# A change to a kernel

A Trainium2 kernel in Tile. Each change is traced through the code before it is run; then its result is given, and at the end why.

## The inputs

From the reference program:

~~~python
D_MODEL = 1024
BATCH = 1
SEQ = 4096
DEPTH = 1
CHUNK = 64
D_MIX = D_MODEL
SB_WIDTH = D_MIX // 2
SB_HEADS = 8
SB_HEAD_DIM = SB_WIDTH // SB_HEADS
SB_QBLOCK = 128
ML_WIDTH = D_MIX - SB_WIDTH
ML_HEADS = 4
ML_HEAD_DIM = ML_WIDTH // ML_HEADS
CONV_K = 4
N_IN = 4 * SB_WIDTH + 5 * ML_WIDTH + 2 * ML_HEADS
EPS = 1e-6
GATE_SCALE = 0.1
kernel_name = "hymba_stickbreaking_mlstm_block"
_drawn_inputs = setup_inputs
def setup_inputs(seed: int = 0) -> dict:
    key = jax.random.key(seed)
    ks = jax.random.split(key, 12)
    x = jax.random.normal(ks[0], (BATCH, SEQ, D_MODEL), jnp.float32)
    norm_g = 1.0 + 0.01 * jax.random.normal(ks[1], (DEPTH, D_MODEL), jnp.float32)
    col_scale = jnp.concatenate([jnp.ones((N_IN - 2 * ML_HEADS,), jnp.float32),
                                 jnp.full((2 * ML_HEADS,), GATE_SCALE, jnp.float32)])
    w_in = jax.random.normal(ks[2], (DEPTH, D_MODEL, N_IN), jnp.float32) * (D_MODEL ** -0.5) * col_scale
    b_igate = 0.1 * jax.random.normal(ks[3], (DEPTH, ML_HEADS), jnp.float32)
    b_fgate = (jnp.linspace(3.0, 6.0, ML_HEADS, dtype=jnp.float32)[None, :]
               + 0.01 * jax.random.normal(ks[4], (DEPTH, ML_HEADS), jnp.float32))
    conv_w = jax.random.normal(ks[5], (DEPTH, CONV_K, 2 * ML_WIDTH), jnp.float32) * (CONV_K ** -0.5)
    conv_b = 0.01 * jax.random.normal(ks[6], (DEPTH, 2 * ML_WIDTH), jnp.float32)
    head_norm_g = 1.0 + 0.01 * jax.random.normal(ks[7], (DEPTH, ML_WIDTH), jnp.float32)
    w_out = jax.random.normal(ks[8], (DEPTH, D_MIX, D_MODEL), jnp.float32) * (D_MIX ** -0.5)
    final_norm_g = 1.0 + 0.01 * jax.random.normal(ks[9], (D_MODEL,), jnp.float32)
    return {"x": x, "norm_g": norm_g, "w_in": w_in, "b_igate": b_igate, "b_fgate": b_fgate,
            "conv_w": conv_w, "conv_b": conv_b, "head_norm_g": head_norm_g,
            "w_out": w_out, "final_norm_g": final_norm_g}
def setup_inputs(seed=0):
    import zlib
    import numpy as np
    out = dict(_drawn_inputs(seed))
    spreads = {}
    factors = {'norm_g': 6.009,
     'b_igate': 200.0,
     'conv_b': 27.427,
     'head_norm_g': 200.0,
     'final_norm_g': 185.208}
    for name, (base, spread) in spreads.items():
        noise = np.random.default_rng([zlib.crc32(name.encode()), seed]).standard_normal(out[name].shape)
        drawn = base * np.exp(spread * noise) if base else spread * noise
        out[name] = __import__('jax').numpy.asarray(drawn.astype(out[name].dtype))
    for name, factor in factors.items():
        out[name] = (out[name] * factor).astype(out[name].dtype)
    return out
~~~

## The kernel

This version passes the check below. Parts that the changes do not touch are left out, as marked.

~~~python
from collections import defaultdict
from contextlib import ExitStack
import concourse.bass as bass
import concourse.tile as tile
from concourse import mybir
from concourse._compat import with_exitstack
from concourse.masks import make_identity
F32 = mybir.dt.float32
F32R = mybir.dt.float32r
F16 = mybir.dt.float16
I32 = mybir.dt.int32
AF = mybir.ActivationFunctionType
# ... lines 13 to 29 left out
T_SLOTS = 12
# ... lines 31 to 60 left out
def dense_pass(ctx, tc, x2, norm_g, win_k, wout_k, fn_g, out2, scr_u, scr_m, dram):
    nc = tc.nc
    V, G, A, PE, SP = nc.vector, nc.gpsimd, nc.scalar, nc.tensor, nc.sync
# ... lines 64 to 80 left out
    V.tensor_scalar(out=gk, in0=gp, scalar1=1.0 / SU, scalar2=None, op0=ALU.mult)
# ... lines 82 to 110 left out
    G.iota(kpos, pattern=[[1, 512]], base=0, channel_multiplier=0, allow_small_or_imprecise_dtypes=True)
    qp0 = pl.tile([128, 1], F32, name="d_qp0")
    G.iota(qp0, pattern=[[0, 1]], base=0, channel_multiplier=1, allow_small_or_imprecise_dtypes=True)
# ... lines 114 to 127 left out
    with tc.For_i(0, SB_H // 2, 1) as pair:
        for odd in range(2):
# ... lines 130 to 132 left out
            with tc.For_i(0, NT, 1) as qb:
# ... lines 134 to 137 left out
                for kb in range(NB - 1, -1, -1):
                    PE.matmul(zps, qT, kT[:, kb * 512:(kb + 1) * 512], start=True, stop=True)
                    A.activation(out=bb, in_=zps, func=AF.Sigmoid, scale=-(SB_D ** -0.5))
                    A.activation(out=ss, in_=zps, func=AF.Sigmoid, scale=SB_D ** -0.5)
# ... lines 142 to 179 left out
        G.tensor_scalar(out=s1, in0=s1, scalar1=1.0 / DM, scalar2=EPS, op0=ALU.mult, op1=ALU.add)
        G.tensor_tensor(out=s1, in0=s1, in1=mh, op=ALU.pow)
        V.scalar_tensor_tensor(out=xt, in0=xt, scalar=s1, in1=fg, op0=ALU.mult, op1=ALU.mult)
        SP.dma_start(out=out2[bass.ds(i * 128, 128), :], in_=xt)
@with_exitstack
def main_pass(ctx, tc, x2, norm_g, win, win_k, b_ig, b_fg, conv_w, conv_b, hn_g, wout_k, fn_g,
              out2, scr_u, scr_m, scr_w, scr_M, scr_E, flag):
    nc = tc.nc
    V, G, A, PE, SP = nc.vector, nc.gpsimd, nc.scalar, nc.tensor, nc.sync
    const = ctx.enter_context(tc.tile_pool(name="const", bufs=1))
    wp = ctx.enter_context(tc.tile_pool(name="wp", bufs=1))
# ... lines 191 to 195 left out
    def ps_tile(tag, shape):
        nb = {"pj": 2, "zu": 3, "at": 1, "o": 2}[tag]
        return pp.tile(shape, F32, tag=tag, name="ps_" + tag, bufs=nb)
    PH = {"kl0": (2560, 1), "kl1": (2560, 1), "v": (2112, 5), "z": (2048, 4), "yx": (2048, 1),
          "bP": (2048, 2), "sA": (2048, 4), "ATh": (2048, 2), "ATl": (2048, 2), "O": (2048, 1),
# ... lines 201 to 204 left out
    def at(g, phase=None, fn=None):
        if phase is None:
            g, phase = g
        acts[g, phase].append(fn)
# ... lines 209 to 229 left out
    def split(h, l, src, eng_l=None):
        A.activation(out=h, in_=src, func=AF.Copy)
        (eng_l or V).tensor_tensor(out=l, in0=src, in1=h.bitcast(F32), op=ALU.subtract)
# ... lines 233 to 235 left out
    class Prep:
        def __init__(self, sid, pieces=None):
            self.sid, self.pieces = sid, pieces
        def top(self):
            m = sm.tile([128, 24], F32, tag="wm", name="wm")
            n = 0
            for r, _, _, _ in self.pieces:
                V.tensor_reduce(out=m[:, n:n + r.shape[1]], in_=r, op=ALU.max, axis=AX.X, apply_absolute_value=True)
                n += r.shape[1]
            mk = m[:, 0:n].rearrange("p (a k) -> p a k", k=KT)
            V.tensor_tensor(out=mk, in0=mk, in1=CT[:, 64:72].unsqueeze(1).to_broadcast([128, n // KT, KT]), op=ALU.mult)
            mx = sm.tile([128, 1], F32, tag="wx", name="wx")
            V.tensor_reduce(out=mx, in_=m[:, 0:n], op=ALU.max, axis=AX.X, apply_absolute_value=True)
            self.mb = sm.tile([128, 128], F32, tag="wmb", name="wmb")
            V.tensor_copy(out=self.mb, in_=mx[:, 0:1].to_broadcast([128, 128]))
        def scale(self):
            ps = ps_tile("zu", [128, 128])
            PE.transpose(ps, self.mb, idf)
            mx = sm.tile([128, 1], F32, tag="wx", name="wx")
            V.tensor_reduce(out=mx, in_=ps, op=ALU.max, axis=AX.X)
            V.tensor_scalar(out=mx, in0=mx, scalar1=1e-30, scalar2=1.0 / W_TOP, op0=ALU.max, op1=ALU.mult)
            V.reciprocal(out=SC[:, self.sid, 0:1], in_=mx)
            V.tensor_scalar(out=SC[:, self.sid, 1:2], in0=mx, scalar1=1.0 / SU, scalar2=None, op0=ALU.mult)
            self.gs = sm.tile([128, KT], F32, tag="wgs", name="wgs")
            V.tensor_scalar(out=self.gs, in0=CT[:, 64:72], scalar1=SC[:, self.sid, 0:1], scalar2=None, op0=ALU.mult)
        def split(self, engines):
            for (r, k0, h, l), e in zip(self.pieces, engines):
                self.mult(r, k0, e)
                A.activation(out=h, in_=r, func=AF.Copy)
                e.tensor_tensor(out=l, in0=r, in1=h, op=ALU.subtract)
        def mult(self, r, k0, e):
            kk, c = r.shape[1], r.shape[2]
            e.tensor_tensor(out=r, in0=r, in1=self.gs[:, k0:k0 + kk].unsqueeze(2).to_broadcast([128, kk, c]), op=ALU.mult)
        def mults(self):
            for r, k0, _, _ in self.pieces:
                self.mult(r, k0, G)
        def highs(self, dsts):
            self.pieces = [(r, k0) + tuple(d()) for (r, k0, _, _), d in zip(self.pieces, dsts)]
# ... lines 274 to 288 left out
    def w_raw(box, rawap):
# ... lines 290 to 292 left out
        box.append(r)
    def w_move(sid, c0, when, dsts):
        prep = Prep(sid)
        raws = [[] for _ in dsts]
        steps = (lambda: prep.top(), lambda: prep.scale(), lambda: prep.mults(), lambda: prep.highs(dsts), lambda: prep.lows())
# ... lines 298 to 301 left out
        at((when[0][0], "post"), fn=begin)
        for w, fn in zip(when[1:], steps):
            at(w, fn=fn)
    def w_first(sid, dst, c0, tag, eng_l=G):
        pieces = []
        for j in range(2):
            r = ph_tile(tag, [128, 4, 128])
            SP.dma_start(out=r, in_=win_k[:, 4 * j:4 * j + 4, c0:c0 + 128])
            pieces.append((r, 4 * j, dst[:, 0, 4 * j:4 * j + 4, :], dst[:, 1, 4 * j:4 * j + 4, :]))
# ... lines 311 to 325 left out
        (eng_l or V).tensor_tensor(out=u[:, 1], in0=src, in1=u[:, 0], op=ALU.subtract)
        u_store(p)
    def x_in(p):
        t = us[p] = stage()
        SP.dma_start(out=t, in_=x2[p * 128:(p + 1) * 128, :])
    rnorm = {}
    def u_stats(p):
        t = us[p]
        ss = rnorm[p] = sm.tile([128, 1], F32, tag="ss", name="ss")
        ss2 = sm.tile([128, 2], F32, tag="ss2", name="ss2")
        for half in range(2):
            A.activation(out=ph_tile("yx", [128, 512]), in_=t[:, half * 512:(half + 1) * 512], func=AF.Square, scale=DM ** -0.5 / SU,
                         accum_out=ss2[:, half:half + 1])
        G.tensor_scalar(out=ss, in0=ss2[:, 0:1], scalar1=ss2[:, 1:2], scalar2=EPS / SU ** 2, op0=ALU.add, op1=ALU.add)
        G.tensor_tensor(out=ss, in0=ss, in1=mhalf[:, 0:1], op=ALU.pow)
    def u_scale(p):
        t = us[p]
        V.tensor_scalar(out=t, in0=t, scalar1=rnorm.pop(p), scalar2=None, op0=ALU.mult)
    ggrid = []
    def grid_consts():
        one = ph_tile("yx", [128, 32])
        gs = const.tile([128, 4, 32], F32R, name="gs")
        V.tensor_reduce(out=one, in_=idf.rearrange("p (a j) -> p j a", a=4), op=ALU.add, axis=AX.X)
        for a in range(4):
            V.tensor_copy(out=gs[:, a, :], in_=one)
        ggrid.append(gs)
# ... lines 352 to 358 left out
    def grid_stats(p):
        t = us[p].rearrange("p (k b i) -> p k b i", k=KT, b=4)
        ss4 = sm.tile([128, 4], F32, tag="ss4", name="ss4")
        for b in range(4):
            A.activation(out=ph_tile("yx", [128, KT, 32]), in_=t[:, :, b, :], func=AF.Square, scale=DM ** -0.5 / SU,
                         accum_out=ss4[:, b:b + 1])
        sq = gq4[p] = sm.tile([128, 2, 4], F32R, tag="sq", name="sq")
        G.tensor_copy(out=sq[:, 0, :], in_=ss4)
        G.tensor_tensor(out=sq[:, 1, :], in0=ss4, in1=sq[:, 0, :].bitcast(F32), op=ALU.subtract)
    def grid_sum(p):
        ps = ps_tile("zu", [128, 2, 4])
# ... lines 370 to 372 left out
        V.tensor_reduce(out=r4, in_=ps.rearrange("p e b -> p b e"), op=ALU.add, axis=AX.X)
        G.tensor_scalar(out=r4, in0=r4, scalar1=EPS / SU ** 2, scalar2=None, op0=ALU.add)
        G.tensor_tensor(out=r4, in0=r4, in1=mhalf, op=ALU.pow)
# ... lines 376 to 388 left out
    def u_T(p, half):
        t, u = us[p], u_of(p)
        ks = slice(4 * half, 4 * half + 4)
        ps = ps_tile("zu", [128, 4, 128])
# ... lines 393 to 396 left out
        V.tensor_tensor(out=u[:, 1, ks, :], in0=ps, in1=u[:, 0, ks, :], op=ALU.subtract)
# ... lines 398 to 401 left out
    def t_quantum(g, wt, B, finish):
        run(g, "pre")
        ps = ps_tile("pj", [128, 512])
# ... lines 405 to 412 left out
        run(g, "post")
    def n_mm(ps, p, w, c0, n, first, last, passes=None):
# ... lines 415 to 421 left out
    def sb_nat(sw, Q, i):
        ps = ps_tile("pj", [128, 512])
# ... lines 424 to 441 left out
    def sb_scales(s):
        for pair in range(2):
            q, k = (inv(WTS[s, f"{n}{pair}"]) for n in "qk")
            for j, f in enumerate((1.0, -1.0)):
                V.tensor_scalar(out=SX[:, s, pair, j:j + 1], in0=q, scalar1=f * SB_D ** -0.5 / S_QKV ** 2, scalar2=k,
                                op0=ALU.mult, op1=ALU.mult)
    def sb_zscales(s):
        for pair in range(2):
            V.tensor_scalar(out=SX[:, s, pair, 2:3], in0=inv(WTS[s, f"z{pair}"]), scalar1=1.0 / (S_QKV * S_A),
                            scalar2=inv(WNS[s]), op0=ALU.mult, op1=ALU.mult)
    def sb_carry(pair):
        G.tensor_copy(out=kh[:, 2 * pair:2 * pair + 2, 0:128], in_=kh[:, 2 * pair:2 * pair + 2, 512:640])
        G.tensor_copy(out=kl[pair][:, :, 0:128], in_=kl[pair][:, :, 512:640])
    def fin_z(sid, key, tag):
        def f(ps):
            t = ph_tile(tag, [128, 512])
            A.activation(out=t, in_=ps, func=AF.Sigmoid, scale=inv(sid))
            if key[0] == "sb":
                c = ph_tile("zc", [128, 512])
                A.activation(out=c, in_=ps, func=AF.Copy, scale=SX[:, key[1] // NB, key[2], 2:3])
# ... lines 462 to 466 left out
    def fin_q(pair):
        def f(ps):
            a, b = 2 * pair, 2 * pair + 1
            lo, hi = slice(0, 64), slice(64, 128)
            A.activation(out=qs[lo, a, :], in_=ps[lo], func=AF.Copy, scale=S_QKV)
            A.activation(out=qs[hi, b, :], in_=ps[hi], func=AF.Copy, scale=S_QKV)
# ... lines 473 to 476 left out
    def fin_k(pair):
        def f(ps):
            a, b = 2 * pair, 2 * pair + 1
            lo, hi = slice(0, 64), slice(64, 128)
            for d, e, h in ((lo, lo, a), (hi, hi, b), (hi, lo, a), (lo, hi, b)):
                A.activation(out=kh[d, h, 128:640], in_=ps[e], func=AF.Copy, scale=S_QKV)
# ... lines 483 to 486 left out
    def fin_v(s, p, ps, scale=S_QKV, gate_scale=None):
        t = ph_tile("v", [128, 4, 128], F16)
        src = ps[:, 0:256].rearrange("p (h d) -> p h d", h=4)
        A.activation(out=t[:, :, 0:64], in_=src, func=AF.Copy, scale=scale)
        V.scalar_tensor_tensor(out=t[:, :, 64:128], in0=src, scalar=scale, in1=t[:, :, 0:64],
# ... lines 492 to 495 left out
    def s1(s, B, u):
        head, half = divmod(u, 2)
        pair, odd = divmod(head, 2)
        z = ps_tile("zu", [128, 2, 256])
# ... lines 500 to 503 left out
        b = ph_tile("bP", [128, 2, 256])
        sg = ph_tile("sA", [128, 2, 256])
        A.activation(out=b, in_=z, func=AF.Sigmoid, scale=SX[:, s, pair, 1:2])
        A.activation(out=sg, in_=z, func=AF.Sigmoid, scale=SX[:, s, pair, 0:1])
# ... lines 508 to 515 left out
        V.tensor_tensor_scan(out=bf, data0=bf, data1=D1[:, ::-1], initial=1.0, op0=ALU.mult, op1=ALU.max)
        G.tensor_tensor(out=sg[:, :, 0:255], in0=sg[:, :, 0:255], in1=b[:, :, 1:256], op=ALU.mult)
# ... lines 518 to 521 left out
    def s2(B, u):
# ... lines 523 to 525 left out
        ps = ps_tile("at", [128, 4, 128])
# ... lines 527 to 532 left out
        h = ph_tile("ATh", [128, 4, 128], F16)
        l = ph_tile("ATl", [128, 4, 128], F16)
        A.activation(out=h[:, i:, :], in_=ps[:, i:, :], func=AF.Copy, scale=S_A)
        V.scalar_tensor_tensor(out=l[:, i:, :], in0=ps[:, i:, :], scalar=S_A, in1=h[:, i:, :], op0=ALU.mult, op1=ALU.subtract)
        ust[B, u] = (h, l)
    otile = {}
    def av(s, head, blocks, first=False):
        o = otile[head]
        for (p, q, t, n) in blocks:
            if p < s * NT:
                continue
            q0 = q * 128
            PE.matmul(o[:, q0:q0 + 128 * n], vt[p][:, head, :], t, start=first, stop=False, skip_group_check=True)
# ... lines 546 to 556 left out
    def s3b(s, B, u):
        head, half = divmod(u, 2)
        if half == 0:
            hl = ust.pop((B, u))
            otile[head] = ps_tile("o", [128, 512])
# ... lines 562 to 571 left out
    def s_flush(B):
        sg = lastd.pop("d")
        ps = ps_tile("at", [128, 4, 128])
        PE.transpose(ps[:, 0, :], sg[:, 1, 128:256], idf)
        h = ph_tile("ATh", [128, 4, 128], F16)
        l = ph_tile("ATl", [128, 4, 128], F16)
        A.activation(out=h[:, 0, :], in_=ps[:, 0, :], func=AF.Copy, scale=S_A)
        V.scalar_tensor_tensor(out=l[:, 0, :], in0=ps[:, 0, :], scalar=S_A, in1=h[:, 0, :], op0=ALU.mult, op1=ALU.subtract)
# ... lines 580 to 591 left out
        V.tensor_tensor(out=t[d], in0=o[d], in1=t[d], op=ALU.add)
# ... lines 593 to 600 left out
    def gate_T(b, which):
        ps = ps_tile("zu", [4, 512])
# ... lines 603 to 612 left out
    def gate_e(b):
        A.activation(out=gt["fa"], in_=gt["fa"], func=AF.Exp, scale=-1.0)
# ... lines 615 to 619 left out
        V.tensor_tensor(out=fm, in0=fm, in1=fa, op=ALU.subtract)
# ... lines 621 to 626 left out
        V.tensor_tensor(out=a, in0=ir, in1=bb, op=ALU.subtract)
# ... lines 628 to 639 left out
        V.tensor_tensor(out=v3(R[0:4]), in0=mp[:, 4 * b:4 * b + 4].unsqueeze(2).to_broadcast([4, 4, 128]), in1=v3(M), op=ALU.subtract)
        V.tensor_tensor(out=v3(R[32:36]), in0=v3(a), in1=v3(M)[:, :, 127:128].to_broadcast([4, 4, 128]), op=ALU.subtract)
        V.scalar_tensor_tensor(out=R[64:68], in0=bb, scalar=-1.0, in1=M, op0=ALU.mult, op1=ALU.subtract)
# ... lines 643 to 646 left out
    def gate_cols(b):
        ps = ps_tile("zu", [128, 4, 128])
# ... lines 649 to 651 left out
        V.tensor_copy(out=COLS[:, 4 * b:4 * b + 4, :, :], in_=src[:, :, 1:4, 0:4])
    ys, mD, mE, mK, mC, mH, mvt = {}, {}, {}, {}, {}, {}, {}
    def fin_conv(sid, s, b, hh, isk):
        grp = (4 if isk else 0) + 2 * s + hh
        hl = halo[:, 2 * hh + isk, :]
        def f(ps):
# ... lines 658 to 662 left out
            A.activation(out=raw[:, 3:515], in_=ps, func=AF.Copy, scale=inv(sid))
            A.activation(out=y, in_=raw[:, 3:515], func=AF.Identity, scale=CT[:, 24 + grp:25 + grp], bias=CT[:, 32 + grp:33 + grp])
# ... lines 665 to 670 left out
    def fin_vo(sw, p, ps):
# ... lines 672 to 674 left out
        A.activation(out=t[:, 0:260].rearrange("p (h e) -> p h e", h=2)[:, :, 0:128],
                     in_=ps[:, 0:256].rearrange("p (h e) -> p h e", h=2), func=AF.Copy, scale=inv(WNS[sw]))
        A.activation(out=t[:, 260:516], in_=ps[:, 256:512], func=AF.Sigmoid, scale=inv(WBS[sw]))
# ... lines 678 to 680 left out
    def ml_load(s, b):
        for hh in range(2):
            h = 2 * s + hh
            mD[hh] = ph_tile("bP", [128, 4, 128])
            mE[hh] = ph_tile("sA", [128, 4, 128])
# ... lines 686 to 692 left out
        V.tensor_tensor(out=D, in0=D, in1=col(b, 2, h).to_broadcast([128, 4, 128]), op=ALU.subtract)
        G.affine_select(out=D, in_=D, pattern=[[0, 4], [1, 128]], base=0, channel_multiplier=-1,
                        compare_op=ALU.is_ge, fill=1e30)
    def ml_exp(hh):
        A.activation(out=mD[hh], in_=mD[hh], func=AF.Exp, scale=-1.0)
    def m1(s, b, hh):
        h = 2 * s + hh
        yq, yk = ys[hh, 0], ys[hh, 1]
        sc = ps_tile("zu", [128, 4, 128])
        kt = ps_tile("at", [128, 4, 128])
# ... lines 703 to 706 left out
        V.tensor_tensor(out=mD[hh], in0=sc, in1=mD[hh], op=ALU.mult)
        kw = ph_tile("ATh", [128, 4, 128])
        V.tensor_tensor(out=kw, in0=kt, in1=col(b, 0, h).to_broadcast([128, 4, 128]), op=ALU.mult)
# ... lines 710 to 712 left out
        V.tensor_copy(out=dec[hh], in_=mE[hh][:, :, 127])
        V.tensor_tensor(out=e, in0=e, in1=ys[hh, 0], op=ALU.mult)
    dec = [const.tile([128, 4], F32, name=f"dec{i}") for i in range(2)]
    def m2(s, b, hh, p0):
# ... lines 717 to 722 left out
        for half, tag in ((0, "o"), (1, "zu")):
            ps = ps_tile(tag, [128, 2, 130])
            for j in range(2):
                c = 2 * half + j
                PE.matmul(ps[:, j, :], mK[hh][:, c, :], vaug(p0 + c, hh), start=True, stop=True)
            for j in range(2):
                c = 2 * half + j
                V.scalar_tensor_tensor(out=C[:, c + 1, :], in0=C[:, c, :], scalar=dec[hh][:, c:c + 1], in1=ps[:, j, :],
                                       op0=ALU.mult, op1=ALU.add)
    def m3(s, b, hh, p0):
        h = 2 * s + hh
        H = ph_tile("ATl", [128, 4, 128])
        dn = sm.tile([128, 4], F32, tag="dn", name="dn")
        bs = sm.tile([128, 4, 6], F32, tag="bs", name="bs")
        mv = sm.tile([128, 4, 2], F32, tag="mv", name="mv")
        qe = mE[hh]
        tiles = []
        for half in range(2):
            ps = ps_tile("zu", [128, 2, 130])
            for j in range(2):
                c = 2 * half + j
                PE.matmul(ps[:, j, :], mD[hh][:, c, :], vaug(p0 + c, hh), start=True, stop=False)
                PE.matmul(ps[:, j, :], qe[:, c, :], mC[hh][:, c, :], start=False, stop=True)
            tiles.append(ps)
            A.activation(out=dn[:, 2 * half:2 * half + 2], in_=ps[:, :, 128], func=AF.Abs)
        V.tensor_tensor(out=dn, in0=dn, in1=COLS[:, 4 * b:4 * b + 4, 1, h], op=ALU.max)
        V.reciprocal(out=dn, in_=dn)
        for c in range(4):
            V.scalar_tensor_tensor(out=H[:, c, :], in0=tiles[c // 2][:, c % 2, 0:128], scalar=dn[:, c:c + 1],
                                   in1=mvt[p0 + c][:, 260 + hh * 128:388 + hh * 128], op0=ALU.mult, op1=ALU.mult)
        for c in range(4):
            V.bn_stats(out=bs[:, c, :], in_=H[:, c, :])
            V.bn_aggr(out=mv[:, c, :], in_=bs[:, c, :])
        rs = sm.tile([128, 4], F32, tag="rs", name="rs")
        G.tensor_scalar(out=rs, in0=mv[:, :, 1], scalar1=EPS, scalar2=None, op0=ALU.add)
        G.tensor_tensor(out=rs, in0=rs, in1=mhalf, op=ALU.pow)
        mH[hh] = (H, mv, rs)
    def m3b(hh):
        H, mv, rs = mH[hh]
        for c in range(4):
            V.tensor_scalar(out=H[:, c, :], in0=H[:, c, :], scalar1=mv[:, c, 0:1], scalar2=rs[:, c:c + 1],
                            op0=ALU.subtract, op1=ALU.mult)
    def m4(s, b, hh):
        h = 2 * s + hh
        H = mH[hh][0]
        ps = ps_tile("at", [128, 4, 128])
        for c in range(4):
            PE.transpose(ps[:, c, :], H[:, c, :], idf)
        z = zs.pop(("ml", hh))
        V.scalar_tensor_tensor(out=z, in0=ps.rearrange("p c l -> p (c l)"), scalar=CT[:, 96 + h:97 + h], in1=z,
                               op0=ALU.mult, op1=ALU.mult)
        mix_store(z, b, 4 + h)
    WT, WN, WB = {}, {}, {}
    WTS, WNS, WBS = {}, {}, {}
    def sb_cols(s):
        return {"z0": C_SBZ + 256 * s, "z1": C_SBZ + 256 * s + 128, "q0": C_SBQ + 256 * s, "q1": C_SBQ + 256 * s + 128,
                "k0": C_SBK + 256 * s, "k1": C_SBK + 256 * s + 128}
    def ml_cols(s):
        return {"z0": C_MZ + 256 * s, "z1": C_MZ + 256 * s + 128, "q0": C_MQ + 256 * s, "q1": C_MQ + 256 * s + 128,
                "k0": C_MK + 256 * s, "k1": C_MK + 256 * s + 128}
    ORD = ["z0", "z1", "q0", "k0", "q1", "k1"]
    ORD2 = ["q0", "k0", "q1", "k1", "z0", "z1"]
    def sb_g(B):
        return SB_SLOTS * B
    def ml_g(B):
        return SB_TOTAL + ML_SLOTS * B
    c_g = SB_TOTAL + ML_TOTAL
    def blk_g(Q):
        return sb_g(Q) if Q < 2 * NB else ml_g(Q - 2 * NB)
    for B in range(2 * NB):
        s = B // NB
        for u in range(8):
            g = sb_g(B) + 5 + u
            at(g, "pre", lambda s=s, B=B, u=u: s1(s, B, u))
            at(g, "mid", lambda B=B, u=u: s1b(B, u))
            at(g + 2, "pre", lambda B=B, u=u: s2(B, u))
            at(g + 3, "pre", lambda s=s, B=B, u=u: s3(s, B, u))
            at(g + 3, "mid", lambda s=s, B=B, u=u: s3b(s, B, u))
        nxt = (B + 1) % NB != 0
        for pair in range(2):
            g = sb_g(B) + 8 + 4 * pair
            if nxt:
# ... lines 805 to 812 stand in the diff
    at(g + 3, "pre", lambda: s_flush2(2 * NB - 1))
    for p in range(4, 128 + 4):
        Q, i = divmod(p, 4)
        gq = blk_g(Q - 1)
        if p < NT:
            if Q == 1:
                at(gq + i, "pre", lambda p=p: x_in(p))
                at(gq + 1 + i, "pre", lambda p=p: (u_stats(p), u_scale(p)))
                gu = gq + i + 3
                at(gu, "pre", lambda p=p: u_T(p, 0))
                at(gu, "mid", lambda p=p: u_T(p, 1))
                at(gu, "post", lambda p=p: u_store(p))
            else:
                at(gq + i - 2, "pre", lambda p=p: x_grid(p))
                at(gq + i, "pre", lambda p=p: grid_stats(p))
                at(gq + i + 1, "mid", lambda p=p: grid_sum(p))
                at(gq + i + 2, "pre", lambda p=p: grid_scale(p))
                gu = gq + i + 2
                at(gu, "mid", lambda p=p: grid_T(p))
                at(gu + 1, "mid", lambda p=p: u_split(p, V if p % 2 else G))
        elif p < 128:
            at(gq + 1 + i, "pre", lambda p=p: u_load(p))
    for b in range(NB):
        g = sb_g(NB + b)
        at(g, "pre", lambda b=b: gate_T(b, 0))
        at(g + 1, "pre", lambda b=b: gate_T(b, 1))
        at(g + 2, "mid", lambda b=b: gate_e(b))
        at(g + 4, "pre", lambda b=b: gate_ln(b))
        at(g + 4, "mid", lambda: G.memset(R, 0.0))
        at(g + 5, "pre", lambda b=b: gate_rows(b))
        at(g + 6, "pre", lambda b=b: gate_max(b))
        at(g + 7, "mid", lambda b=b: gate_args(b))
        at(g + 10, "mid", lambda b=b: gate_exp(b))
        at(g + 11, "pre", lambda b=b: gate_cols(b))
    for B in range(2 * NB):
        s, b = divmod(B, NB)
        g = ml_g(B)
        p0 = 4 * (2 * NB + B)
        at(g + 5, "post", lambda s=s, b=b: ml_load(s, b))
        for hh in range(2):
            at(g + 6 + hh, "post", lambda s=s, b=b, hh=hh: ml_prep(s, b, hh))
            at(g + 7 + hh, "mid", lambda hh=hh: ml_exp(hh))
            at(g + 7 + hh, "mid", lambda hh=hh: m_qe(hh))
            at(g + 8 + hh, "post", lambda s=s, b=b, hh=hh: m1(s, b, hh))
            at(g + 10 + hh, "pre", lambda s=s, b=b, hh=hh, p0=p0: m2(s, b, hh, p0))
            at(g + 11 + hh, "mid", lambda s=s, b=b, hh=hh, p0=p0: m3(s, b, hh, p0))
            at(g + 12 + hh, "mid", lambda hh=hh: m3b(hh))
            at(g + 14 + hh, "pre", lambda s=s, b=b, hh=hh: m4(s, b, hh))
    def dst_T(key):
        def f():
            WT[key] = wt_tile()
            return WT[key][:, 0], WT[key][:, 1]
        return f
    def dst_N(store, sw, tag, i):
        def f():
            if sw not in store:
                store[sw] = wn_tile(tag)
            return [store[sw][:, j, :, 128 * i:128 * i + 128] for j in range(2)]
        return f
    for name in ORD:
        WTS[0, name] = new_sid()
    WNS[0] = new_sid()
    def steps(g, *offs):
        return [(g + o, ph) for o, ph in offs]
    for sw in range(1, 4):
        cols = sb_cols(sw) if sw < 2 else ml_cols(sw - 2)
        sb = sw < 3
        for i, name in enumerate(ORD):
            gi = blk_g(NB * sw - 7 + i)
            WTS[sw, name] = new_sid()
            if sb:
                when = steps(gi, (0, "pre"), (1, "pre"), (2, "mid"), (2, "post"), (6, "pre"), (6, "post"))
            else:
                when = steps(gi, (4, "pre"), (5, "mid"), (6, "mid"), (6, "post"), (8, "pre"), (8, "post"))
            w_move(WTS[sw, name], cols[name], when, [dst_T((sw, name))])
        gi = blk_g(NB * sw - 1)
        nx = gi + (SB_SLOTS if sb else ML_SLOTS)
        c0 = C_SBV + 256 * sw if sw < 2 else C_MV + 256 * (sw - 2)
        WNS[sw] = new_sid()
        w_move(WNS[sw], c0, steps(gi, (-1, "pre"), (1, "pre"), (2, "mid"), (2, "post"), (4, "mid"), (4, "post")),
               [dst_N(WN, sw, "wna", i) for i in range(2)])
        if sw > 1:
# ... lines 895 to 897 left out
            lo = (4, "post") if sw == 2 else (2, "mid")
            w_move(WBS[sw], c0, steps(nx, (-2, "pre"), (-1, "mid"), (0, "mid"), (0, "post"), hi, lo),
# ... lines 900 to 902 left out
    def total_top(src, n, top, out_scale, out_back, back):
        ps = ps_tile("zu", [128, 8])
        PE.matmul(ps[:, 0:n], ones, src, start=True, stop=True)
        mx = sm.tile([128, 1], F32, tag="wx", name="wx")
        V.tensor_reduce(out=mx, in_=ps[:, 0:n], op=ALU.max, axis=AX.X)
        V.tensor_scalar(out=mx, in0=mx, scalar1=1e-30, scalar2=1.0 / top, op0=ALU.max, op1=ALU.mult)
        V.reciprocal(out=out_scale, in_=mx)
        V.tensor_scalar(out=out_back, in0=mx, scalar1=back, scalar2=None, op0=ALU.mult)
    def wo_top(i):
        box = []
        def ld():
            r = stage()
            SP.dma_start(out=r, in_=wout_k[:, i, :])
            box.append(r)
        at(g3 + 2 * i, "pre", ld)
        at(g3 + 2 * i + 1, "mid", lambda: V.tensor_reduce(out=wom[:, i:i + 1], in_=box.pop(), op=ALU.max, axis=AX.X,
# ... lines 919 to 922 left out
    TW = []
    def tw_alloc():
        for _ in range(3):
            TW.append([wp.tile([128, 4, 512], F16, tag="wT", name="wT", bufs=T_SLOTS) for _ in range(2)])
        t = wp.tile([128, 2, 4, 512], F16, tag="wna", name="wna", bufs=2)
        TW.append([t[:, 0], t[:, 1]])
    at(g3 + 17, "post", tw_alloc)
    def wo_build(j, g):
        w, ops, tmp = [], {}, {}
        def ld():
            for k in (j, 4 + j):
                r = stage()
                SP.dma_start(out=r, in_=wout_k[:, k, :])
                w.append(r)
        def scale(i):
            A.activation(out=w[i], in_=w[i], func=AF.Copy, scale=SO[:, 0:1])
            ops.update({0: w[0][:, 0:512]} if i == 0 else {2: w[1][:, 0:512], 4: w[1][:, 512:1024]})
# ... lines 940 to 972 left out
        at(g + 3, "pre", lambda: scale(0))
        at(g + 4, "pre", lambda: scale(1))
        at(g + 5, "post", lambda: combine(0))
# ... lines 976 to 979 left out
        for o, gw in (((0, 2), (6, "post")), ((4, 1), (7, "mid")), ((3, 5), (8, "pre")), ((6,), (8, "mid"))):
# ... lines 981 to 984 left out
    def tw_load(o):
# ... lines 986 to 988 left out
        TW.append(t)
# ... lines 990 to 1003 left out
    def m_load(p):
        mt[p] = []
        for i in (2 * p, 2 * p + 1):
# ... lines 1007 to 1011 left out
            for j in range(2):
                t = ph_tile("zv"[p % 2], [128, 4, 128])
                SP.dma_start(out=t, in_=scr_m[i, :, 4 * j:4 * j + 4, :])
                mt[p].append(t)
# ... lines 1016 to 1025 left out
    def m_scale(p, js):
        for j in js:
            A.activation(out=mt[p][j], in_=mt[p][j], func=AF.Copy, scale=un[p][:, 4:5])
    def m_combine(p):
# ... lines 1030 to 1033 left out
        else:
            s1, s3, s2, s4 = (ph_tile("sA", [128, 4, 128]) for _ in range(4))
        G.tensor_tensor(out=s1, in0=a21, in1=a22, op=ALU.add)
        G.tensor_tensor(out=s2, in0=s1, in1=a11, op=ALU.subtract)
        G.tensor_tensor(out=s4, in0=a12, in1=s2, op=ALU.subtract)
        G.tensor_tensor(out=s3, in0=a11, in1=a21, op=ALU.subtract)
# ... lines 1040 to 1057 left out
        V.scalar_tensor_tensor(out=t, in0=ps, scalar=un[p][:, 5:6], in1=t, op0=ALU.mult, op1=ALU.add)
    def c_square(p, i, half):
# ... lines 1060 to 1062 left out
        A.activation(out=ph_tile("kl0", [128, 512]), in_=xt[t][:, half * 512:(half + 1) * 512], func=AF.Square, scale=DM ** -0.5,
# ... lines 1064 to 1067 left out
    def c_step(p, o):
        if o == 0:
            cps[p] = [ps_tile(tag, [128, 512]) for tag in ("pj", "o", "zu")]
# ... lines 1071 to 1095 left out
        G.tensor_scalar(out=ss, in0=ss2[:, 0:1], scalar1=ss2[:, 1:2], scalar2=EPS, op0=ALU.add, op1=ALU.add)
        G.tensor_tensor(out=ss, in0=ss, in1=mhalf[:, 0:1], op=ALU.pow)
# ... lines 1098 to 1102 left out
            V.scalar_tensor_tensor(out=hsl, in0=hsl, scalar=ss, in1=fng[half], op0=ALU.mult, op1=ALU.mult)
            if i == NT - 1:
                SP.dma_start(out=out2[i * 128:(i + 1) * 128, half * 512:(half + 1) * 512], in_=hsl)
        if i < NT - 1:
            SP.dma_start(out=out2[i * 128:(i + 1) * 128, :], in_=t)
    seq = []
    for p in range(NP):
        seq += [(p, 0), (p - 1, 6)] if p else [(p, 0)]
        seq += [(p, o) for o in ((1, 2, 3, 4, 5) if p < NP - 1 else (1, 3, 2, 5, 4, 6))]
    where = {po: n for n, po in enumerate(seq)}
    def atp(t, fn):
        at(c_g + t // 2, "mid" if t % 2 else "pre", fn)
    for p in range(NP):
        t0 = where[p, 0]
        for i in (2 * p, 2 * p + 1):
            atp(t0 - 5, lambda i=i: x_load(i))
        atp(t0 - 15, lambda p=p: m_load(p))
        atp(t0 - 12, lambda p=p: m_top(p, (0, 1)))
        atp(t0 - 10, lambda p=p: m_top(p, (2, 3)))
        atp(t0 - 8, lambda p=p: m_bound(p))
        atp(t0 - 7, lambda p=p: m_scale(p, (2, 3)))
        atp(t0 - 6, lambda p=p: m_scale(p, (0, 1)))
        atp(t0 - 6, lambda p=p: m_combine(p))
        atp(t0 - 5, lambda p=p: m_high(p, (0, 2, 6)))
        atp(t0 - 3, lambda p=p: m_high(p, (1, 3)))
        atp(t0 - 2, lambda p=p: m_high(p, (4, 5)))
        atp(t0 - 2, lambda p=p: m_low(p, (0, 1)))
        atp(t0 - 1, lambda p=p: m_low(p, (2, 3)))
        atp(t0, lambda p=p: m_low(p, (4, 5, 6)))
        n = where[p, 4] + 1 if p == NP - 1 else where[p, 5] + 1
        atp(n, lambda p=p: c_norm(2 * p))
        atp(n + 1, lambda p=p: c_out(2 * p))
        n = where[p, 6] + 1
        atp(n, lambda p=p: c_norm(2 * p + 1))
        atp(n + 1, lambda p=p: c_out(2 * p + 1))
    with tc.manual_schedule():
        x_in(0)
        crow = ph_tile("O", [128, 3, 128])
        A.dma_start(out=crow[0:8, 0, :], in_=norm_g[0].rearrange("(g p) -> g p", p=128))
        G.memset(mhalf, -0.5)
        A.activation(out=mp[:, 0:1], in_=mhalf[0:4, 0:1], func=AF.Square)
        make_identity(nc, idf)
        pn = WN[0] = wn_tile("wna")
        for name in ORD:
            WT[0, name] = wt_tile()
        vraw = wp.tile([128, KT, 264], F32, tag="wna", name="vraw", bufs=2)
        for j in range(2):
            SP.dma_start(out=vraw[:, 4 * j:4 * j + 4, 0:256], in_=win_k[:, 4 * j:4 * j + 4, C_SBV:C_SBV + 256])
        SP.dma_start(out=vraw[:, :, 256:264], in_=win_k[:, :, C_G:C_G + 8])
        x_in(1)
        pv = Prep(WNS[0], [])
        V.memset(acc, 0.0)
        G.memset(D1, 0.0)
        G.memset(ones, 1.0)
        G.memset(D1[:, 255:256], 1.0)
        V.memset(mp[:, 0:1], 0.0)
        V.memset(R, 0.0)
        def consts(j, n, c):
            ps = ps_tile("zu", [128, 128])
            PE.transpose(ps[:, 0:n], crow[0:n, j, :], idf[0:n, 0:n])
            V.tensor_copy(out=CT[:, c:c + n], in_=ps[:, 0:n])
        def wfill(name, tag):
            return w_first(WTS[0, name], WT[0, name], sb_cols(0)[name], tag)
        u32 = {}
        def u_first(p):
            t, u = us.pop(p), u_of(p)
            u32[p] = wt_tile().rearrange("p a k t -> p (a k t)").bitcast(F32).rearrange("p (k t) -> p k t", k=KT)
            for half in range(2):
                ks = slice(4 * half, 4 * half + 4)
                ps = ps_tile("zu", [128, 4, 128])
                for k in range(4):
                    c = (4 * half + k) * 128
                    PE.transpose(ps[:, k, :], t[:, c:c + 128], idf)
                if half:
                    A.activation(out=u32[p][:, ks, :], in_=ps, func=AF.Copy)
                else:
                    V.tensor_copy(out=u32[p][:, ks, :], in_=ps)
        def u_parts(p, eng):
            u = u_of(p)
            A.activation(out=u[:, 0], in_=u32[p], func=AF.Copy)
# ... lines 1183 to 1190 stand in the diff
            fin_v(0, p, vps.pop(p), SV[:, 0:1], 1.0 / SU)
        def v_top():
            m = sm.tile([128, 24], F32, tag="wm", name="wm")
            V.tensor_reduce(out=m[:, 0:KT], in_=vraw, op=ALU.max, axis=AX.X, apply_absolute_value=True)
            mx = sm.tile([128, 1], F32, tag="wx", name="wx")
            V.tensor_reduce(out=mx, in_=m[:, 0:KT], op=ALU.max, axis=AX.X)
            pv.mb = sm.tile([128, 128], F32, tag="wmb", name="wmb")
            V.tensor_copy(out=pv.mb, in_=mx[:, 0:1].to_broadcast([128, 128]))
        def v_scale():
            pv.scale()
            V.tensor_scalar(out=SV, in0=SC[:, WNS[0], 0:1], scalar1=S_QKV, scalar2=None, op0=ALU.mult)
        def gk(k0):
            return CT[:, 64 + k0:68 + k0].unsqueeze(2).to_broadcast([128, 4, 264])
        warm = ps_tile("o", [128, 512])
        for i in range(WARM):
            PE.matmul(warm[:, 0:128], idf, idf, start=True, stop=True)
# ... lines 1207 to 1252 stand in the diff
        sb_zero(0)
        sb_zero(1)
        SP.dma_start(out=crow[0:32, 1, :], in_=conv_w[0].rearrange("t (g p) -> (t g) p", p=128))
        SP.dma_start(out=crow[32:40, 1, :], in_=conv_b[0].rearrange("(g p) -> g p", p=128))
# ... lines 1257 to 1274 stand in the diff
        at(10, "post", lambda: G.tensor_tensor(out=pn[:, 1], in0=vraw, in1=pn[:, 0], op=ALU.subtract))
        def const_rest():
            consts(1, 40, 0)
            consts(2, 4, 96)
            grid_consts()
            kc = CT[:, 0:40].rearrange("p (t g) -> p t g", t=5)[:, :, 4:8]
            V.tensor_scalar(out=kc, in0=kc, scalar1=128.0 ** -0.5, scalar2=None, op0=ALU.mult)
        at(6, "mid", const_rest)
        for Q in range(4 * NB):
            g = blk_g(Q)
            sw = Q // NB
            b = Q % NB
            if sw < 2:
                sid = {name: WTS[sw, name] for name in ORD}
                fin = {"z0": fin_z(sid["z0"], ("sb", Q, 0), "z"), "z1": fin_z(sid["z1"], ("sb", Q, 1), "z"),
                       "q0": fin_q(0), "q1": fin_q(1), "k0": fin_k(0), "k1": fin_k(1)}
                order = ORD if Q else ORD2
            else:
                s = sw - 2
                sid = {name: WTS[sw, name] for name in ORD}
                fin = {"z0": fin_z(sid["z0"], ("ml", 0), "zml"), "z1": fin_z(sid["z1"], ("ml", 1), "zml"),
                       "q0": fin_conv(sid["q0"], s, b, 0, 0), "k0": fin_conv(sid["k0"], s, b, 0, 1),
                       "q1": fin_conv(sid["q1"], s, b, 1, 0), "k1": fin_conv(sid["k1"], s, b, 1, 1)}
                order = ORD if Q == 2 * NB else ORD2
            for i, name in enumerate(order):
                t_quantum(g + (i if Q else 2 + i), WT[sw, name], Q, fin[name])
            if Q == 0:
                continue
            if sw < 2:
                for i in range(4):
                    gi = g + 6 + i // 2
                    run(gi, "pre" if i % 2 == 0 else "mid")
                    sb_nat(sw, Q, i)
                    if i % 2:
                        run(gi, "post")
            else:
                for i in range(4):
                    gi = g + 6 + i
                    run(gi, "pre")
                    ps = ps_tile("pj", [128, 512])
                    n_mm(ps, 4 * Q + i, WN[sw], 0, 256, True, True)
                    run(gi, "mid")
                    n_mm(ps, 4 * Q + i, WB[sw], 256, 256, True, True)
                    fin_vo(sw, 4 * Q + i, ps)
                    run(gi, "post")
        at(c_g + 2, "post", load_fng)
        def flag_max(src, dst, n):
            pt = ps_tile("zu", [n, src.shape[0]])
            PE.transpose(pt, src, idf[0:src.shape[0], 0:src.shape[0]])
            V.tensor_reduce(out=dst, in_=pt, op=ALU.max, axis=AX.X)
        at(c_g + 8, "mid", lambda: flag_max(acc, accT, 2))
        at(c_g + 9, "mid", lambda: flag_max(accT, flag, 1))
        for n, (p, o) in enumerate(seq):
            run(c_g + n // 2, "mid" if n % 2 else "pre")
            c_step(p, o)
            if n % 2:
                run(c_g + n // 2, "post")
        for g in range(c_g + len(seq) // 2, c_g + len(seq) // 2 + 4):
            for phase in ("pre", "mid", "post"):
                run(g, phase)
        assert not acts, list(acts)[:10]
_INS = ["x", "norm_g", "w_in", "b_igate", "b_fgate", "conv_w", "conv_b", "head_norm_g", "w_out", "final_norm_g"]
_OUTS = [((1, 4096, 1024), "float32")]
def kernel(**inputs):
    import numpy as _np
    import concourse.bacc as _bacc
    import concourse.tile as _tile
    from concourse import mybir as _mybir
    from concourse.bass_utils import run_bass_kernel_spmd as _run
    nc = _bacc.Bacc("TRN2", target_bir_lowering=False, num_devices=1)
    arrays, args = {}, []
    for name in _INS:
        a = _np.ascontiguousarray(inputs[name])
        arrays[f"in_{name}_dram"] = a
        args.append(nc.dram_tensor(f"in_{name}_dram", a.shape, _mybir.dt.from_np(a.dtype), kind="ExternalInput").ap())
    for i, (shape, dtype) in enumerate(_OUTS):
        dt = _mybir.dt.from_np(_np.dtype(dtype))
        args.append(nc.dram_tensor(f"out_{i}_dram", shape, dt, kind="ExternalOutput").ap())
    with _tile.TileContext(nc) as tc:
        hymba_kernel(tc, *args)
# ... lines 1355 to 1357 left out
~~~

## The check

Each version is built for the chip and then run in the instruction-level simulator with its race detector on. The run must end, and the outputs must be finite and agree with the reference within bounds. A version can fail by a data race, a semaphore race, a deadlock, NaN or inf, wrong values, a read of memory that it has not written, or a refusal by the build. The simulator fills memory that was never written with NaN and refuses most reads of bytes that still belong to an earlier tile. Tile gives a tile its slot at its first write; tiles of one tag take their slots in the order in which the code first writes them, while other ready work may be reordered; a deadlock over slots is found when the kernel is built.

## Change 1, to the kernel above

~~~diff
--- before.py
+++ after.py
@@ -805,8 +805,7 @@
                 at(g, "mid", lambda pair=pair: sb_carry(pair))
             elif B + 1 < 2 * NB:
                 at(g, "mid", lambda pair=pair: sb_zero(pair))
-    at(sb_g(0) + 4, "pre", lambda: sb_scales(0))
-    at(sb_g(0) + 5, "post", lambda: sb_zscales(0))
+    at(sb_g(0) + 4, "mid", lambda: sb_scales(0))
     at(sb_g(NB) - 1, "post", lambda: (sb_scales(1), sb_zscales(1)))
     g = sb_g(2 * NB) + 5
     at(g + 1, "mid", lambda: s_flush(2 * NB - 1))
@@ -1183,8 +1182,8 @@
             eng.tensor_tensor(out=u[:, 1], in0=u32[p], in1=u[:, 0], op=ALU.subtract)
             u_store(p)
         vps = {}
-        def v_mm(p):
-            ps = vps[p] = ps_tile("pj", [128, 512])
+        def v_mm(p, tag):
+            ps = vps[p] = ps_tile(tag, [128, 512])
             for k in range(KT):
                 PE.matmul(ps[:, 0:264], u32[p][:, k, :], vraw[:, k, :], start=(k == 0), stop=(k == KT - 1))
         def v_fin(p):
@@ -1207,46 +1206,43 @@
         u_stats(0)
         u_scale(0)
         consts(0, KT, 64)
-        u_first(0)
-        u_stats(1)
-        x_in(2)
-        qk = [wfill("q0", "ATh")]
-        x_in(3)
-        qk += [wfill("k0", "ATl"), wfill("q1", "bP"), wfill("k1", "sA")]
         V.tensor_tensor(out=vraw[:, 0:4], in0=vraw[:, 0:4], in1=gk(0), op=ALU.mult)
         G.tensor_tensor(out=vraw[:, 4:8], in0=vraw[:, 4:8], in1=gk(4), op=ALU.mult)
+        u_first(0)
+        x_in(2)
+        x_in(3)
+        qk = [wfill("q0", "ATh"), wfill("k0", "ATl"), wfill("q1", "bP"), wfill("k1", "sA")]
+        u_stats(1)
         u_scale(1)
-        v_mm(0)
+        v_mm(0, "pj")
+        u_stats(2)
         u_first(1)
+        u_scale(2)
         v_top()
-        u_stats(2)
-        v_mm(1)
+        v_mm(1, "pj")
+        u_stats(3)
+        u_first(2)
+        u_scale(3)
         v_scale()
+        v_mm(2, "o")
         v_fin(0)
-        u_scale(2)
-        u_first(2)
-        u_stats(3)
+        u_first(3)
+        qk[0].top()
         v_fin(1)
-        qk[0].top()
+        u_parts(0, G)
+        u_parts(1, G)
         run(0, "pre")
-        v_mm(2)
+        v_mm(3, "o")
         run(0, "mid")
         run(0, "post")
+        qk[0].scale()
+        qk[0].split([V, V])
+        v_fin(2)
+        u_parts(2, V)
+        u_parts(3, G)
+        qk[1].top()
+        v_fin(3)
         run(1, "pre")
-        qk[0].scale()
-        u_scale(3)
-        u_first(3)
-        qk[0].split([G, V])
-        u_parts(0, V)
-        u_parts(1, V)
-        v_fin(2)
-        qk[1].top()
-        v_mm(3)
-        qk[1].scale()
-        qk[1].split([G, V])
-        u_parts(2, V)
-        v_fin(3)
-        u_parts(3, V)
         run(1, "mid")
         run(1, "post")
         sb_alloc()
@@ -1257,18 +1253,21 @@
         SP.dma_start(out=crow[0:4, 2, :], in_=hn_g[0].rearrange("(g p) -> g p", p=128))
         SP.dma_start(out=gb[:, 0:1], in_=b_ig.rearrange("o h -> h o"))
         SP.dma_start(out=gb[:, 1:2], in_=b_fg.rearrange("o h -> h o"))
-        qk[2].top()
-        at(2, "mid", qk[2].scale)
-        at(2, "mid", lambda: qk[2].split([G, V]))
-        at(2, "post", qk[3].top)
-        at(3, "mid", qk[3].scale)
-        at(3, "mid", lambda: qk[3].split([G, V]))
+        at(2, "mid", qk[1].scale)
+        at(2, "mid", lambda: qk[1].split([V, V]))
+        at(2, "mid", qk[2].top)
+        at(3, "mid", qk[2].scale)
+        at(3, "mid", lambda: qk[2].split([G, V]))
+        at(3, "mid", qk[3].top)
+        at(4, "pre", qk[3].scale)
+        at(4, "pre", lambda: qk[3].split([G, V]))
         for i, name in enumerate(("z0", "z1")):
             box = []
-            at(2, "pre", lambda i=i, name=name, box=box: box.append(wfill(name, ("ATh", "ATl")[i])))
-            at(3 + i, "post" if i == 0 else "pre", lambda box=box: box[0].top())
-            at(4 + i, "mid", lambda box=box: box[0].scale())
-            at(4 + i, "mid", lambda box=box: box[0].split([G, V]))
+            at(2, "post", lambda i=i, name=name, box=box: box.append(wfill(name, ("ATh", "ATl")[i])))
+            at(4 + i, "mid" if i == 0 else "pre", lambda box=box: box[0].top())
+            at(5 + i, "pre", lambda box=box: box[0].scale())
+            at(5 + i, "pre", lambda box=box: box[0].split([G, V]))
+        at(6, "pre", lambda: sb_zscales(0))
         vs = vraw.rearrange("p k c -> p (k c)")
         at(8, "mid", lambda: G.tensor_scalar(out=vs, in0=vs, scalar1=SC[:, WNS[0], 0:1], scalar2=None, op0=ALU.mult))
         at(10, "pre", lambda: A.activation(out=pn[:, 0], in_=vraw, func=AF.Copy))
~~~

### Trace

1. Hunks in order.
 - `sb_scales(0)` moves from (4, pre) to (4, mid), and its neighbour `sb_zscales(0)` leaves (5, post). Both touch `SX` and read `SC`.
 - `v_mm` takes a tag: PSUM "pj" for p = 0, 1 and "o" for p = 2, 3.
 - The startup sequence is reordered. The `vraw` scaling by `gk` precedes `u_first(0)`. The calls `u_stats`, `u_scale`, `u_first`, `v_mm`, `v_fin`, `u_parts`, `top`, `scale`, `split` and `run` change places. `u_parts` 0, 1 and 3 move to G or V, and the first `split` becomes [V, V].
 - qk[1..3] go to (2, mid), (3, mid) and (4, pre). The z fills go to (2, post), z tops to (4, mid) and (5, pre), z scales and splits to (5, pre) and (6, pre), and `sb_zscales(0)` to (6, pre).

2. Scales. Does `sb_scales(0)` see all four `SC` columns? It reads `inv` of q0, q1, k0, k1. q0's scale runs before `run(1, "pre")`, k0's at (2, mid), q1's at (3, mid) and k1's at (4, pre). (4, mid) follows all four. The first reader is `s1(0,0,0)` at (5, pre), `scale=SX[:, s, pair, 1:2]`. Left at (4, pre), the call would have run ahead of k1's scale, because it is registered earlier; the move to mid avoids that. Closed.

3. `sb_zscales(0)` at (6, pre). `at` appends, so the order within a phase is registration order. The loop registers i = 1 `scale` and `split` at (5+1, pre) first, and `at(6, "pre", lambda: sb_zscales(0))` comes after the loop. z0 was scaled at (5, pre), and `WNS[0]` in `v_scale`. The first reader is `fin_z` for z0. Block 0 uses `order = ORD2` and slot `g + 2 + i`, so q0=2, k0=3, q1=4, k1=5, z0=6, z1=7. `t_quantum` begins with `run(g, "pre")`, so `SX[..., 2:3]` is written before slot 6's finish reads it. Closed.

4. Weights against those slots. q0 is split before `run(1, "pre")` and used in slot 2. k0 is split at (2, mid), used in 3. q1 is split at (3, mid), used in 4. k1 is split at (4, pre), used in 5. z0 is split at (5, pre), used in 6. z1 is split at (6, pre), used in 7. Each split precedes its slot's matmuls, k1, z0 and z1 by a whole slot. Nothing reads a `WT` tile before its `split` writes it.

5. Raw tile slots. Each `w_first` takes two tiles of its tag.
 - "ATh" has 2 slots: q0's pieces, then z0's at (2, post). q0's last readers are in `qk[0].split([V, V])`, before slot 2.
 - "ATl" has 2 slots: k0's pieces, then z1's at (2, post). k0's last readers are at (2, mid), one phase earlier. With the old fill at (2, pre) this would have been a fill ahead of its release; the fill moved too.
 - The next user of both is `s2(0,0)` at slot 5+2 = 7, pre. z0 is finished at (5, pre), z1 at (6, pre).
 - "bP" has 2 slots: q1's pieces, released at (3, mid), with `s1` first at (5, pre). "sA" has 4: k1's two, released at (4, pre).
 No first write stands ahead of the release it needs.

6. Small tiles "wmb" and "wgs", whose buffer counts are not printed. Can two be live together? The sequence is v top, v scale; q0 top, q0 scale and split; k0 top, k0 scale and split; q1 top, q1 scale and split; k1 top, k1 scale and split; z0 top (4, mid), z0 scale and split (5, pre); z1 top (5, pre), z1 scale (6, pre). At (5, pre), i = 0 registers scale and split before i = 1 registers top. So even one buffer suffices.

7. "ss". Order: stats 0, scale 0; stats 1, scale 1; stats 2, `u_first(1)`, scale 2; stats 3, `u_first(2)`, scale 3. One `ss` is live at a time, and `rnorm.pop(p)` finds its key. Each `u_first(p)` follows `u_scale(p)`: p=1 and p=2 as listed, and p=3 after `u_scale(3)`. `us.pop(p)` follows `x_in(p)` in every case.

8. Stage slots. The count behind `stage()` is left out. At `x_in(3)` the live inputs are 1, 2 and 3, with 0 consumed by `u_first(0)`. In the earlier order `x_in(3)` also stood before `u_first(1)` and after `u_first(0)`, so the demand is the same set of tiles. `x_in(4)` comes at `run(0, "pre")`, now after `u_first(3)`, so fewer inputs are live than before, when 3 still was. Demand does not rise.

9. PSUM. "pj" has 2 banks: p0 and p1 take both, and `v_fin(0)` and `v_fin(1)` precede the first `t_quantum`. "o" has 2 banks: `warm`, then p2, then p3. p3 needs `warm`'s bank; `warm` has only matmuls, written earlier on the same queue. The next "o" tile is `otile[0]` from `s3b` at slot 8, after `v_fin(2)` and `v_fin(3)`. 264 fp32 columns are 1056 bytes, within a 2 KiB bank. Total banks stay 2+3+1+2 = 8.

10. Written bits. `v_mm(2)` and `v_mm(3)` leave bits set on columns 0 to 263 of both "o" banks. Could `s3b` accumulate onto them? The body of `s3b` is partly left out, but the "o" banks are reused by head after head, each leaving set bits over its columns, and `av` carries `start=first`. The Trainium skill's PSUM page states that a first matmul clears bits over the whole bank for the quadrants it writes. Head 2 onward already starts on bits set by an earlier head, so heads 0 and 1 meet no new state.

11. `vraw`. Its scaling reads `CT[:, 64:72]`, written by `consts(0, KT, 64)` one line above, and `vraw`, filled by DMAs issued earlier. `v_mm(0)` and `v_top` both follow the multiplication, once each. Later `at(8, "mid")` multiplies `vs`, long after `v_mm(3)`. `v_fin(0)` follows `v_scale()`, which writes `SV` and `SC`; `v_fin(2)` and `v_fin(3)` follow their matmuls.

12. `u32` tiles come from `wt_tile`, with `T_SLOTS = 12`. Four `u32` and six `WT` tiles make ten, as before. Even with every `u32` live there is room. `u_parts(p)` follows `u_first(p)` for all p, and slot 2's matmuls follow `u_parts(3, G)`.

13. Legality of `u_parts` on G. `in0=u32[p]` and `in1=u[:, 0]` are SBUF, with an SBUF output; PSUM is not touched. The GPSIMD engine has no access to PSUM but runs SBUF elementwise work, and `Prep.split` already runs the same mixed subtract on G. The arithmetic is the same subtraction. The high part is written by A and read by G, which is an ordinary cross-engine dependence that the framework tracks.

14. Leftover actions. `run(0, ·)` and `run(1, ·)` hold `x_in(4)`, `x_in(5)` and `u_stats(4)`, `u_scale(4)`. `x_in(4)` at (0, pre) precedes (1, pre). New registrations lie at slots 2 to 6, all run by block 0's six quanta, so the closing `assert not acts` is not disturbed. `vps.pop`, `box[0]` and the default-bound `box=box` are consistent.

15. Weighing. The riskiest new access is z1's fill of "ATl" at (2, post), and k0's `split` at (2, mid) closes it. Next is `sb_zscales(0)` at (6, pre), closed by its registration after the loop. The remaining uncertainty is in the left-out bodies of `s3b`, `stage` and `u_of`, on which no new demand was found. The forecast is a pass.

Verdict before the run: it passes the check (chance of passing: 88 in 100).

### Result

The version passed the check. It also gave the right result on a Trainium2 chip.

## Why change 1 passed

A near version read memory that it had not written, or went out of bounds:

~~~text
RuntimeError: Attempt to read data for sbuf tensor SC_87 (id: 7) accessed memory that's uninitialized
~~~

From that version to this one:

~~~diff
--- before.py
+++ after.py
@@ -806,5 +806,5 @@
             elif B + 1 < 2 * NB:
                 at(g, "mid", lambda pair=pair: sb_zero(pair))
-    at(sb_g(0) + 4, "pre", lambda: sb_scales(0))
+    at(sb_g(0) + 4, "mid", lambda: sb_scales(0))
     at(sb_g(NB) - 1, "post", lambda: (sb_scales(1), sb_zscales(1)))
     g = sb_g(2 * NB) + 5
~~~

`SX` for set 0 is computed from the `SC` entries of q0, k0, q1 and k1. Of the four, k1 is scaled last: `qk[3].scale`, which writes `SC[:, self.sid, 0:1]` and `SC[:, self.sid, 1:2]`, now stands at (4, "pre").

`at` appends to `acts[g, phase]`. `at(sb_g(0) + 4, ..., lambda: sb_scales(0))` is registered before the startup block registers `at(4, "pre", qk[3].scale)`. With both in (4, "pre"), the reader would be issued first, and Tile orders a read only behind writes already traced.

The near version did exactly that. Its message, a read of `SC_87` that is uninitialized, likely names the k1 entry read for pair 1, since q0, k0 and q1 are scaled by (3, "mid"). The only differing line is the move to `at(sb_g(0) + 4, "mid", ...)`, which places the read after the whole "pre" phase and before `s1` reads `SX` at (5, "pre").

`sb_zscales(0)` shares (6, "pre") with z1's scale, and is safe because it is registered after the loop. The deciding rule comes from the code (`append`, with `run` taken in list order; its body is not printed); the message agrees with it. In the kernel before the change, k1 was scaled at (3, "mid"), which protected the same `sb_scales(0)` at (4, "pre").

The trace in hindsight. The forecast was right. No step that bears on the verdict is false. Step 1 is inexact in its listing: `u_parts` 0, 1 and 3 all move from V to G, and k0's `split` becomes [V, V] as well as q0's. Step 2 decided it: it named the four `SC` entries, put k1's scale at (4, pre), and said that `sb_scales(0)` left there "would have run ahead of k1's scale, because it is registered earlier". The near version's run shows this. Step 3 applied the same registration rule to `sb_zscales(0)`. The final ranking put the z1 fill of "ATl" first and `sb_zscales(0)` second, and left out the `SC` read of `sb_scales(0)`, which is where the near version broke. Steps 8, 10 and 12 leaned on the left-out bodies of `stage`, `s3b` and `wt_tile`, while step 6 needed no buffer count, since one buffer suffices; the pass and the chip run settle those doubts for this version.

To carry over. When deferred actions are moved between phases, list for each reader the phase of every producer, and where both share a phase compare their registration order, since a reader registered first reads its scale entry before it is written.
